# Finishing the last quarter of token block 1 on TensorE through PSUM, with the final statistics, adds and stores re-divided among the engines

A Trainium2 kernel in raw Bass, reviewed for correctness before it was run.

## The reference

~~~python
import jax, jax.numpy as jnp
from jax import lax
import numpy as np
D_MODEL = 2048
BATCH = 1
SEQ = 256
DEPTH = 1
CHUNK = 64
Q_BLOCK = 128
CONV_WIDTH = D_MODEL // 2
CONV_GROUPS = 8
CONV_K = 3
V_DIM = 128
N_HEADS = (D_MODEL - CONV_WIDTH) // V_DIM
QK_NOPE = 128
QK_ROPE = 64
Q_RANK = 768
KV_RANK = 512
ATTN_WIDTH = N_HEADS * V_DIM
MIX_WIDTH = CONV_WIDTH + ATTN_WIDTH
IN_WIDTH = 3 * CONV_WIDTH + Q_RANK + KV_RANK + QK_ROPE
D_FF = 4 * D_MODEL
ROPE_THETA = 10000.0
EPS = 1e-6
NEG_INF = -1e30
kernel_name = "hybrid_conv_mla_sandwich_block"
def rms_norm(x, g):
    x32 = x.astype(jnp.float32)
    y = x32 * lax.rsqrt(jnp.mean(x32 * x32, axis=-1, keepdims=True) + EPS)
    return (y * g.astype(jnp.float32)).astype(x.dtype)
def group_rms_norm(x, g, n_groups):
    b, s, w = x.shape
    y = rms_norm(x.reshape(b, s, n_groups, w // n_groups), g.reshape(n_groups, w // n_groups))
    return y.reshape(b, s, w)
def apply_rope(x, cos, sin):
    x32 = x.astype(jnp.float32)
    x1, x2 = jnp.split(x32, 2, axis=-1)
    return jnp.concatenate([x1 * cos - x2 * sin, x2 * cos + x1 * sin], axis=-1).astype(x.dtype)
def short_conv_causal(u, w):
    rhs = w[:, None, :].astype(u.dtype)
    return lax.conv_general_dilated(
        u, rhs, window_strides=(1,), padding=[(CONV_K - 1, 0)],
        dimension_numbers=("NWC", "WIO", "NWC"), feature_group_count=u.shape[-1])
def chunk_causal_mla(q_nope, q_rope, k_nope, k_rope, v):
    s_len = q_nope.shape[1]
    scale = (QK_NOPE + QK_ROPE) ** -0.5
    chunk_id = jnp.arange(s_len) // CHUNK
    outs = []
    for start in range(0, s_len, Q_BLOCK):
        end = start + Q_BLOCK
        s = (jnp.einsum("bqhd,bkhd->bhqk", q_nope[:, start:end], k_nope[:, :end],
                        preferred_element_type=jnp.float32)
             + jnp.einsum("bqhr,bkr->bhqk", q_rope[:, start:end], k_rope[:, :end],
                          preferred_element_type=jnp.float32)) * scale
        visible = chunk_id[None, :end] <= chunk_id[start:end, None]
        s = jnp.where(visible, s, NEG_INF)
        p = jax.nn.softmax(s, axis=-1).astype(v.dtype)
        outs.append(jnp.einsum("bhqk,bkhd->bqhd", p, v[:, :end]))
    return jnp.concatenate(outs, axis=1)
def hybrid_mixer(h, w_in, conv_w, q_norm_g, w_uq, kv_norm_g, w_ukv, conv_out_g, attn_out_g, w_o):
    b, s, _ = h.shape
    proj = h @ w_in
    cuts = np.cumsum([CONV_WIDTH, CONV_WIDTH, CONV_WIDTH, Q_RANK, KV_RANK]).tolist()
    u, gate_b, gate_c, c_q, c_kv, k_rope_raw = jnp.split(proj, cuts, axis=-1)
    y_conv = gate_b * short_conv_causal(gate_c * u, conv_w)
    y_conv = group_rms_norm(y_conv, conv_out_g, CONV_GROUPS)
    q = (rms_norm(c_q, q_norm_g) @ w_uq).reshape(b, s, N_HEADS, QK_NOPE + QK_ROPE)
    q_nope, q_rope = q[..., :QK_NOPE], q[..., QK_NOPE:]
    kv = (rms_norm(c_kv, kv_norm_g) @ w_ukv).reshape(b, s, N_HEADS, QK_NOPE + V_DIM)
    k_nope, v = kv[..., :QK_NOPE], kv[..., QK_NOPE:]
    pos = jnp.arange(s, dtype=jnp.float32)
    inv_freq = jnp.power(ROPE_THETA, -jnp.arange(0, QK_ROPE, 2, dtype=jnp.float32) / QK_ROPE)
    ang = pos[:, None] * inv_freq[None, :]
    cos, sin = jnp.cos(ang), jnp.sin(ang)
    q_rope = apply_rope(q_rope, cos[None, :, None, :], sin[None, :, None, :])
    k_rope = apply_rope(k_rope_raw, cos[None], sin[None])
    o = chunk_causal_mla(q_nope, q_rope, k_nope, k_rope, v)
    y_attn = group_rms_norm(o.reshape(b, s, ATTN_WIDTH), attn_out_g, N_HEADS)
    return jnp.concatenate([y_conv, y_attn], axis=-1) @ w_o
def setup_inputs(seed: int = 0) -> dict:
    key = jax.random.key(seed)
    ks = jax.random.split(key, 17)
    def w(k, shape, fan_in):
        return jax.random.normal(k, shape, jnp.float32) * (fan_in ** -0.5)
    def gain(k, n):
        return 1.0 + 0.05 * jax.random.normal(k, (DEPTH, n), jnp.float32)
    return {
        "x": jax.random.normal(ks[0], (BATCH, SEQ, D_MODEL), jnp.float32),
        "pre_mix_g": gain(ks[1], D_MODEL),
        "w_in": w(ks[2], (DEPTH, D_MODEL, IN_WIDTH), D_MODEL),
        "conv_w": w(ks[3], (DEPTH, CONV_K, CONV_WIDTH), CONV_K),
        "q_norm_g": gain(ks[4], Q_RANK),
        "w_uq": w(ks[5], (DEPTH, Q_RANK, N_HEADS * (QK_NOPE + QK_ROPE)), Q_RANK),
        "kv_norm_g": gain(ks[6], KV_RANK),
        "w_ukv": w(ks[7], (DEPTH, KV_RANK, N_HEADS * (QK_NOPE + V_DIM)), KV_RANK),
        "conv_out_g": gain(ks[8], CONV_WIDTH),
        "attn_out_g": gain(ks[9], ATTN_WIDTH),
        "w_o": w(ks[10], (DEPTH, MIX_WIDTH, D_MODEL), MIX_WIDTH),
        "post_mix_g": gain(ks[11], D_MODEL),
        "pre_mlp_g": gain(ks[12], D_MODEL),
        "w_up": w(ks[13], (DEPTH, D_MODEL, D_FF), D_MODEL),
        "w_down": w(ks[14], (DEPTH, D_FF, D_MODEL), D_FF),
        "post_mlp_g": gain(ks[15], D_MODEL),
    }
def reference(x, pre_mix_g, w_in, conv_w, q_norm_g, w_uq, kv_norm_g, w_ukv, conv_out_g,
              attn_out_g, w_o, post_mix_g, pre_mlp_g, w_up, w_down, post_mlp_g):
    for l in range(DEPTH):
        h = rms_norm(x, pre_mix_g[l])
        y = hybrid_mixer(h, w_in[l], conv_w[l], q_norm_g[l], w_uq[l], kv_norm_g[l], w_ukv[l],
                         conv_out_g[l], attn_out_g[l], w_o[l])
        x = x + rms_norm(y, post_mix_g[l])
        h = rms_norm(x, pre_mlp_g[l])
        m = jnp.square(jax.nn.relu(h @ w_up[l])) @ w_down[l]
        x = x + rms_norm(m, post_mlp_g[l])
    return x
_drawn_inputs = setup_inputs
def setup_inputs(seed=0):
    import zlib
    import numpy as np
    out = dict(_drawn_inputs(seed))
    spreads = {}
    factors = {}
    for name, (base, spread) in spreads.items():
        noise = np.random.default_rng([zlib.crc32(name.encode()), seed]).standard_normal(out[name].shape)
        drawn = base * np.exp(spread * noise) if base else spread * noise
        out[name] = __import__('jax').numpy.asarray(drawn.astype(out[name].dtype))
    for name, factor in factors.items():
        out[name] = (out[name] * factor).astype(out[name].dtype)
    return out
~~~

## The kernel before

This version passed the check below.

Parts that the change does not touch are left out, as marked.

~~~python
from contextlib import ExitStack
import concourse.bass as bass
from concourse import mybir
F32 = mybir.dt.float32
F32R = mybir.dt.float32r
ALU = mybir.AluOpType
ACT = mybir.ActivationFunctionType
AX_X = mybir.AxisListType.X
P = 128
SEQ = 256
TB = SEQ // P
D = 2048
CW = 1024
N_HEADS = 8
NOPE = 128
ROPE = 64
V_DIM = 128
Q_RANK = 768
KV_RANK = 512
D_FF = 8192
CHUNK = 64
BLK = 32
EPS = 1e-6
SCALE = float(NOPE + ROPE) ** -0.5
MASKED = -1e30
W = 512
KC = D // P
LAT = Q_RANK + KV_RANK + ROPE
LAT0 = 3 * CW
PAIRS = N_HEADS // 2
QW = 2 * (NOPE + ROPE)
FF_STRIPS = D_FF // W
WARM_UP = 10
XT_PARTS = [(0, 1), (1, 2)] + [(c, c + 2) for c in range(2, KC, 2)]
RAW = 4
AHEAD = 4
SINGLE = 8
A_SLOT = {FF_STRIPS - 2: 4, FF_STRIPS - 1: 8}
G_MIX, G_MLP, G_Q, G_KV, G_CONV, G_ATT = 0, 16, 32, 38, 42, 50
G_ROWS = G_ATT + N_HEADS
S_CONV, S_OUT = 3, 9
CONV_PARTS = "ucb" * 2
# ... lines 43 to 241 left out
def hybrid_block(nc, t, out):
    steps, tail, quads, batches = plan()
    BATCH = {(kind, i): n for n, (kind, i, _) in enumerate(batches)}
    NQ_TAIL = min(n for what, n, _ in tail if what == "mm")
    NQ_ALL = max(quads) + 1
    LOOP = range(2, FF_STRIPS - 2)
    NQ = NQ_TAIL - 8 * len(LOOP)
    assert NQ % RAW == 0 and (2 * NQ) % AHEAD == 0
    with ExitStack() as ctx:
        def sem(name):
            return ctx.enter_context(nc.semaphore(name))
        def tensor(stack, name, shape, dt=F32):
            return stack.enter_context(nc.sbuf_tensor(name, shape, dt))
# ... lines 255 to 285 left out
        KV_AT = 4
        with ExitStack() as mixer:
# ... lines 288 to 305 left out
            kqT = tensor(mixer, "kqT", [P, 4, 2, TB, 2, BLK])
            qrT_sb = tensor(mixer, "qrT_sb", [P, SEQ])
            probs = tensor(mixer, "probs", [P, 2, 3 * P])
            probsT = tensor(mixer, "probsT_sb", [P, 2, 3 * P])
            o_sb = tensor(mixer, "o_sb", [P, 2, TB, V_DIM])
            o_sq = tensor(mixer, "o_sq", [P, 2, TB, V_DIM])
            conv_w = tensor(mixer, "conv_w", [P, 3, W])
            blk = tensor(mixer, "blk", [P, 4, TB, 4, BLK])
        x_res = tensor(ctx, "x_res", [P, TB, D])
        g_post_mix = tensor(ctx, "g_post_mix", [P, D])
        acc = tensor(ctx, "acc", [P, TB, D])
        g_post_mlp = tensor(ctx, "g_post_mlp", [P, D])
        a_sb = tensor(ctx, "a_sb", [P, TB, W])
        a_blk = tensor(ctx, "a_blk", [P, 4, TB, 4, BLK])
        aT_raw = tensor(ctx, "aT_raw", [P, 4, TB, 4, BLK])
        gained = tensor(ctx, "gained", [P, TB, W])
        ps = ctx.enter_context(nc.psum_tensor("ps", [P, 8, W], F32))
        ident_landed, gains_landed = sem("ident_landed"), sem("gains_landed")
        w_chunk_landed = [sem(f"w_chunk_landed{c}") for c in range(SINGLE)]
        w_first_landed = {n: sem(f"w_first_landed{n}") for n in range(SINGLE // 4, RAW)}
        tables_landed = sem("tables_landed")
        x_landed = sem("x_landed")
        xT_landed = [sem(f"xT_landed{part}") for part in range(len(XT_PARTS))]
        raw_landed = [sem(f"raw_landed{i}") for i in range(RAW)]
        x_res_landed, g_mix_landed, g_mlp_landed = sem("x_res_landed"), sem("g_mix_landed"), sem("g_mlp_landed")
        out_landed = sem("out_landed")
        hi_ready, lo_ready, half_used = sem("hi_ready"), sem("lo_ready"), sem("half_used")
        chunk_hi_ready, chunk_lo_ready = sem("chunk_hi_ready"), sem("chunk_lo_ready")
        ones_ready = sem("ones_ready")
        xT_hi_ready, xT_lo_ready = sem("xT_hi_ready"), sem("xT_lo_ready")
        ss_x_ready, rstd_x_ready = sem("ss_x_ready"), sem("rstd_x_ready")
        strip_out_act, strip_out_dve = sem("strip_out_act"), sem("strip_out_dve")
# ... lines 338 to 361 left out
        x2_ready, hT_filled = sem("x2_ready"), sem("hT_filled")
        hT_hi_ready, hT_lo_ready = sem("hT_hi_ready"), sem("hT_lo_ready")
        ss_x2_ready, rstd_x2_ready = sem("ss_x2_ready"), sem("rstd_x2_ready")
        relu_ready, a_ready = sem("relu_ready"), sem("a_ready")
        a_turned, aT_landed = sem("a_turned"), sem("aT_landed")
        aT_hi_ready, aT_lo_ready = sem("aT_hi_ready"), sem("aT_lo_ready")
        acc_added = sem("acc_added")
        m_gained_pool = sem("m_gained_pool")
        m_squared, m_gained = sem("m_squared"), sem("m_gained")
        ss_m_ready, rstd_m_ready = sem("ss_m_ready"), sem("rstd_m_ready")
        m_block0_done, last_added, last_gained = sem("m_block0_done"), sem("last_added"), sem("last_gained")
        scaled_ready = sem("scaled_ready")
        y_scaled, x2_pool_ready = sem("y_scaled"), sem("x2_pool_ready")
        result_dve, result_pool = sem("result_dve"), sem("result_pool")
        m_partial_ready, std_m_ready, m_gained_late = sem("m_partial_ready"), sem("std_m_ready"), sem("m_gained_late")
        dve_own, pool_own = sem("dve_own"), sem("pool_own")
        w_in, w_uq, w_ukv, w_o, w_up, w_down = (t[n][0] for n in ("w_in", "w_uq", "w_ukv", "w_o", "w_up", "w_down"))
        x_dram = t["x"][0].rearrange("(b p) d -> p b d", p=P)
        out_dram = out[0].rearrange("(b p) d -> p b d", p=P)
        def rows(w, k0, nk, cols):
            return w[k0 * P:(k0 + nk) * P, cols].rearrange("(c p) n -> p c n", p=P)
        def quad_source(n):
            z = quads[n]
            if z["kind"] == "in":
                return rows(w_in, 4 * z["q"], 4, slice(z["col"], z["col"] + z["width"]))
            if z["kind"] == "kv":
                return rows(w_ukv, 0, 4, slice(z["p"] * W, (z["p"] + 1) * W))
            if z["kind"] == "q":
                return rows(w_uq, 3 * z["part"], 3, slice(z["p"] * QW, (z["p"] + 1) * QW))
            if z["kind"] == "out":
                return rows(w_o, 4 * z["q"], 4, slice(z["col"], z["col"] + W))
# ... lines 393 to 418 left out
        conv_rows = nc.dram_tensor("conv_rows", (2, 2 + SEQ, W), F32, kind="Internal").ap()
        mix_rows = nc.dram_tensor("mix_rows", (4, BLK, 4, 8 * BLK), F32, kind="Internal").ap()
# ... lines 421 to 423 left out
            return flat.rearrange("p (g b c i) -> p g b c i", g=4, b=TB, c=4)
        lat_landed = as_blocks(kqT.rearrange("p g e b h i -> p (g e b h i)"))
        o_landed = lat.rearrange("p b n -> p (b n)")[:, 0:4 * P].rearrange("p (g s i) -> p g s i", g=4, s=4)
        qT = lat.rearrange("p b n -> p (b n)")[:, 4 * P:8 * P].rearrange("p (b h n) -> p b h n", b=TB, h=2)
        def conv_landed(h):
            return as_blocks(b_sb[:, h].rearrange("p b n -> p (b n)"))
        def landing(kind, i):
            if kind == "kq":
                return kqT.rearrange("p g e b h i -> p g (e b h i)")
            if kind == "conv":
                return conv_landed(i).rearrange("p g b c i -> p g (b c i)")
            if kind == "o":
                return o_landed.rearrange("p g s i -> p g (s i)")
            return lat_landed.rearrange("p g b c i -> p g (b c i)")
        FRONT, REST = slice(0, 3 * W), slice(3 * W, D)
        STORES = [(0, FRONT), (0, REST), (1, slice(0, 2 * W)), (1, slice(2 * W, 3 * W)), (1, REST)]
        def m_add_index(what, q):
            return 2 * int(what[-1]) + q - 2
        X2_DVE = 4
        X2_POOL = (4, 5)
        def x2_block_part(a):
            return a // 2, a % 2
        def hT_parts(a):
            if a < X2_DVE:
                tb, q = x2_block_part(a)
                return [(4 * q + c, slice(tb * P, (tb + 1) * P), slice(c * P, (c + 1) * P)) for c in range(4)]
            return [(2 * a + c, slice(0, SEQ), slice(c * SEQ, (c + 1) * SEQ)) for c in range(2)]
        RESIDUAL_QUAD = min(n for n, z in quads.items() if z["kind"] == "out") + 11
        def turned(tile, at, tb):
            return tile[:, at:at + 4, tb * P:(tb + 1) * P].rearrange("p c (g i) -> p c g i", g=4)
        def blocked(tb):
            return aT_raw[:, :, tb].rearrange("p g c i -> p c g i")
# ... lines 456 to 472 left out
        def _(sp):
# ... lines 474 to 527 left out
            for n in range(RAW, NQ):
# ... lines 529 to 533 left out
                if n == 7:
                    sp.dma_start(ident[:], t["ident"]).then_inc(ident_landed, 16)
                    sp.dma_start(cos_t, t["cos"]).then_inc(tables_landed, 16)
                    sp.dma_start(sin_t, t["sin"]).then_inc(tables_landed, 16)
# ... lines 538 to 549 left out
                if n == RESIDUAL_QUAD + 2:
                    sp.dma_start(x_res[:], x_dram).then_inc(x_res_landed, 16)
            with sp.Fori(LOOP.start, LOOP.stop) as j:
                for i in range(8):
# ... lines 554 to 556 left out
                    else:
                        src = w_down[bass.ds((j - 1) * W, W), (i - 4) * W:(i - 3) * W].rearrange(
                            "(c p) n -> p c n", p=P)
                    load_quad(i % RAW, src)
                    if i == 2:
                        sp.wait_ge(aT_lo_ready, j - 1)
                        move_blocks(j)
            for n in range(NQ_TAIL, NQ_ALL):
                sp.wait_ge(lo_ready, 2 * (n - RAW) + 2)
                load_quad(n % RAW, quad_source(n))
                if n in (NQ_TAIL + 2, NQ_TAIL + 10, NQ_TAIL + 14):
                    j = FF_STRIPS - {2: 3, 10: 2, 14: 1}[n - NQ_TAIL]
                    sp.wait_ge(aT_lo_ready, j)
                    move_blocks(j + 1)
            sp.dma_start(g_post_mlp[:], t["post_mlp_g"].to_broadcast([P, D])).then_inc(g_mlp_landed, 16)
            done_by_dve = 0
            for tb, cols in STORES:
                if (tb, cols) == (0, REST):
                    sp.wait_ge(result_pool, 1)
                else:
                    done_by_dve += 1
                    sp.wait_ge(result_dve, done_by_dve)
                sp.dma_start(out_dram[:, tb, cols], x_res[:, tb, cols]).then_inc(out_landed, 16)
            sp.wait_ge(out_landed, 16 * len(STORES))
        @block.tensor
        def _(pe):
            def product(bank, width, lhs, k, wk, first, last, tbs=range(TB)):
                hi, lo = wk
                for tb in tbs:
                    dst = ps[:, bank + tb, 0:width]
                    x_hi, x_lo = blocks(lhs[0], k, tb), blocks(lhs[1], k, tb)
                    nc.tensor.matmul(dst, x_hi, hi, start=first, stop=False)
                    nc.tensor.matmul(dst, x_lo, hi, start=False, stop=False)
                    mm = nc.tensor.matmul(dst, x_hi, lo, start=False, stop=last)
                return mm
            def first_quads(k, wk):
                hi, lo = wk
                pe.wait_ge(hi_ready if k % 2 else chunk_hi_ready, k // 2 + 1)
                pe.wait_ge(xT_hi_ready, k + 1)
# ... lines 596 to 778 left out
                base = (j - LOOP.start) * 16 + 2 * NQ
                pe.wait_ge(relu_ready, j)
                for i in range(4):
                    for k in range(4):
                        if k % 2 == 0:
                            pe.wait_ge(lo_ready, base + (2 * i + k // 2 + 1))
                        mm = product(0, W, (xT_hi, xT_lo), 4 * i + k, chunk_of(i, k, W),
                                     i == 0 and k == 0, i == 3 and k == 3)
                        if k % 2:
                            mm.then_inc(half_used, 1)
                pe.wait_ge(aT_lo_ready, j)
                for i in range(4):
                    down_quad(i, base + (8 + 2 * i), (j - 1) * 4 + (i - 1))
            for what, a, b in tail:
                step(what, a, b)
        @block.scalar
        def _(act):
            def split_hi(slot, raw_slot, first, size, used, landed_sem, landed):
                if used is not None:
                    act.wait_ge(half_used, used)
                act.wait_ge(landed_sem, landed)
                nc.scalar.activation(w_hi[:, slot, 0:size], raw[:, raw_slot, first:first + size],
                                     ACT.Copy).then_inc(hi_ready, 1)
            def split_static(h):
                n = h // 2
                if n >= NQ_ALL:
                    return
                first, size = half_shape(h)
                landed = w_first_landed[n] if n in w_first_landed and h % 2 == 0 else raw_landed[n % RAW]
                split_hi(h % AHEAD, n % RAW, first, size, h - AHEAD + 1 if h >= AHEAD else None,
                         landed, 16 * (n // RAW + 1))
            def scaled_out(dst, bank, width, scale):
                for tb in range(TB):
                    ins = nc.scalar.activation(dst[tb], ps[:, bank + tb, 0:width], ACT.Copy,
# ... lines 813 to 819 left out
            def relu_out(j, done, bank=0):
# ... lines 821 to 823 left out
                ins.then_inc(relu_ready, 1)
            def hidden_hi(j, at=0, shifted=False):
                if shifted:
                    act.wait_ge(a_turned, 1)
# ... lines 828 to 839 left out
            def step(what, a, b):
# ... lines 841 to 850 left out
                elif what == "xT":
# ... lines 852 to 854 left out
                    nc.scalar.activation(xT_hi[:, a], xT_raw[:, a], ACT.Copy,
                                         scale=gains[:, G_MIX + a:G_MIX + a + 1]).then_inc(xT_hi_ready, 1)
                elif what == "x_stats":
                    act.wait_ge(x_landed, 32)
# ... lines 859 to 928 left out
                elif what == "probsT" and b == 1:
                    act.wait_ge(probsT_filled, 2 * a + 2)
                    if a:
                        act.wait_ge(pv_done, a)
                    nc.scalar.activation(probsT[:, 1], ps[:, 7, 0:3 * P], ACT.Copy).then_inc(probsT1_ready, 1)
                elif what == "o_split":
                    act.wait_ge(blk_landed, landed(("o", a)))
# ... lines 936 to 994 left out
                elif what == "y_block":
# ... lines 996 to 1004 left out
                    nc.scalar.activation(std_y[:, a:a + 1], ss_strip[:, a, 3:4], ACT.Sqrt, scale=1.0 / D,
                                         bias=mean_sq[:, 3 + a, 0:1]).then_inc(std_y_ready, 1)
                elif what == "h_split":
                    act.wait_ge(hT_filled, a + 1)
# ... lines 1009 to 1012 left out
                elif what == "x2_stats":
                    act.wait_ge(x2_ready, X2_DVE + 2)
                    act.wait_ge(x2_pool_ready, len(X2_POOL))
                    for tb in range(TB):
                        nc.scalar.activation(acc[:, tb], x_res[:, tb], ACT.Square,
# ... lines 1018 to 1025 left out
                elif what == "m_square":
                    act.wait_ge(acc_added, 4 * FF_STRIPS + a - 3)
                    if a:
                        act.wait_ge(m_squared, a)
                    for tb in range(TB):
                        ins = nc.scalar.activation(a_sb[:, tb], acc[:, tb, a * W:(a + 1) * W], ACT.Square,
                                                   accum_out=ss_strip[:, tb, a:a + 1])
                    ins.then_inc(m_squared, 1)
                elif what.startswith("m_add"):
                    tb, i = int(what[-1]), m_add_index(what, a)
                    act.wait_ge(last_added, i + 1)
                    act.wait_ge(m_squared, 2 + i)
                    nc.scalar.activation(a_sb[:, tb], acc[:, tb, a * W:(a + 1) * W], ACT.Square,
                                         accum_out=ss_strip[:, tb, a:a + 1]).then_inc(m_squared, 1)
                    if a == 3:
                        act.wait_ge(m_squared, 2 + i + 1)
                        act.wait_ge(m_partial_ready, tb + 1)
                        nc.scalar.activation(std_m[:, tb:tb + 1], ss_strip[:, tb, 3:4], ACT.Sqrt, scale=1.0 / D,
                                             bias=mean_sq[:, 6 + tb, 0:1]).then_inc(std_m_ready, 1)
                        if tb == 0:
                            act.wait_ge(rstd_m_ready, 1)
                            act.wait_ge(last_gained, 1)
                            nc.scalar.activation(a_sb[:, 0], gained[:, 0], ACT.Copy,
                                                 scale=rstd_m[:, 0:1]).then_inc(scaled_ready, 1)
            for what, a, b in steps:
                step(what, a, b)
            with act.Fori(LOOP.start, LOOP.stop) as j:
                base = (j - LOOP.start) * 16 + 2 * NQ
                for i in range(16):
                    if i == 7:
                        relu_out(j, base + 8)
                    slot = (i + AHEAD) // 2 % RAW
                    split_hi(i % AHEAD, slot, (i % 2) * 2 * W, 2 * W, base + (i + 1), raw_landed[slot],
                             (j - LOOP.start) * 32 + 16 * ((2 * NQ + i + AHEAD) // (2 * RAW) + 1))
                hidden_hi(j)
            for what, a, b in tail:
                step(what, a, b)
        @block.vector
        def _(dve):
            def own(ins):
# ... lines 1066 to 1078 left out
            def gained_lo(hi, lo, bank, gain):
# ... lines 1080 to 1083 left out
                return ins
            def hidden_lo(j, at=0):
                dve.wait_ge(aT_hi_ready, j + 1)
                for tb in range(TB):
# ... lines 1088 to 1120 left out
            def first_down(i, done):
                dve.wait_ge(half_used, done)
                dve.wait_ge(ss_x2_ready, 2)
                bank = 4 + 2 * (i % 2)
                nc.vector.tensor_copy(acc[:, :, i * W:(i + 1) * W], ps[:, bank:bank + 2]).then_inc(acc_added, 1)
            def add_down(i, done, added):
                dve.wait_ge(half_used, done)
                dve.wait_ge(acc_added, added)
                m = acc[:, :, i * W:(i + 1) * W]
                bank = 4 + 2 * (i % 2)
                nc.vector.tensor_tensor(m, m, ps[:, bank:bank + 2], ALU.add).then_inc(acc_added, 1)
            def finish(tb, cols, src):
                dve.wait_ge(rstd_m_ready, tb + 1)
                nc.vector.scalar_tensor_tensor(
                    out=x_res[:, tb, cols], in0=src, scalar=rstd_m[:, tb:tb + 1],
                    in1=x_res[:, tb, cols], op0=ALU.mult, op1=ALU.add).then_inc(result_dve, 1)
            def step(what, a, b):
                if what in ("mm", "mm_b1"):
# ... lines 1139 to 1148 left out
                elif what == "xT":
# ... lines 1150 to 1153 left out
                    nc.vector.scalar_tensor_tensor(
                        out=xT_lo[:, a], in0=xT_raw[:, a], scalar=gains[:, G_MIX + a:G_MIX + a + 1],
                        in1=f32(xT_hi[:, a]), op0=ALU.mult, op1=ALU.subtract).then_inc(xT_lo_ready, 1)
                elif what == "lat_turn":
                    dve.wait_ge(strip_out_act, a + 1)
# ... lines 1159 to 1193 left out
                elif what == "krT":
                    dve.wait_ge(krT_filled, 1)
                    nc.vector.tensor_copy(krT[:], ps[:, 6, 0:SEQ]).then_inc(krT_ready, 1)
                elif what == "kv_out":
                    dve.wait_ge(half_used, 2 * b + 2)
# ... lines 1199 to 1204 left out
                elif what == "qrT":
                    dve.wait_ge(qrT_filled, a + 1)
                    nc.vector.tensor_copy(qrT_sb[:], ps[:, 4, 0:SEQ]).then_inc(qrT_ready, 1)
                elif what == "scores":
                    i, bank = 2 * a + b, (6, 7)[b]
# ... lines 1210 to 1217 left out
                    nc.vector.tensor_scalar(neg_max[:, s:s + 2], row_max[:, s:s + 2], -SCALE, None,
                                            ALU.mult).then_inc(neg_max_ready, 1)
                elif what == "probsT" and b == 0:
                    dve.wait_ge(probsT_filled, 2 * a + 1)
# ... lines 1222 to 1224 left out
                elif what == "pv":
# ... lines 1226 to 1230 left out
                    nc.vector.tensor_tensor(o_sb.rearrange("p h b n -> p (h b) n"),
                                            ps[:, 6].rearrange("p (s n) -> p s n", n=V_DIM),
                                            inv_sum[:].unsqueeze(2).to_broadcast([P, 4, V_DIM]),
                                            ALU.mult).then_inc(o_ready, 1)
                elif what == "o_squares":
                    dve.wait_ge(o_sq_ready, a + 1)
                    nc.vector.reduce_sum(ss_o[:], o_sq.rearrange("p h b n -> p (h b) n"), AX_X
                                         ).then_inc(ss_o_ready, 1)
                elif what == "o_norm":
                    dve.wait_ge(rstd_o_ready, a + 1)
                    o = o_sb.rearrange("p h b n -> p (h b) n")
                    nc.vector.tensor_tensor(o, o, rstd_o[:].unsqueeze(2).to_broadcast([P, 4, V_DIM]),
                                            ALU.mult).then_inc(o_normed, 1)
                elif what == "conv_out" and CONV_PARTS[a] == "c":
                    dve.wait_ge(half_used, 2 * b + 2)
# ... lines 1246 to 1284 left out
                elif what == "y_out":
                    dve.wait_ge(half_used, 2 * b + 2)
                    dve.wait_ge(g_mix_landed, 16)
                    for tb in (1, 0):
                        if tb == 0:
                            dve.wait_ge(y_squared, 2 * a + 1)
                        nc.vector.tensor_tensor(
                            acc[:, tb, a * W:(a + 1) * W], ps[:, y_bank(a) + tb],
                            g_post_mix[:, a * W:(a + 1) * W], ALU.mult).then_inc(y_out, 1)
                elif what == "y_partial":
                    dve.wait_ge(y_squared, 6)
                    nc.vector.reduce_sum(ss_row[:], ss_strip[:, :, 0:3], AX_X).then_inc(ss_y_ready, 1)
                elif what == "y_block":
                    dve.wait_ge(std_y_ready, a + 1)
                    nc.vector.reciprocal(rstd_row[:, a:a + 1], std_y[:, a:a + 1]).then_inc(rstd_y_ready, 1)
                elif what == "y_last":
                    dve.wait_ge(y_squared, 7 + a)
                    nc.vector.tensor_tensor(acc[:, a, 3 * W:], ps[:, y_bank(3) + a],
                                            g_post_mix[:, 3 * W:], ALU.mult).then_inc(y_out, 1)
                elif what == "x2" and a not in X2_POOL:
                    parts = [x2_block_part(a)] if a < X2_DVE else [(0, 3), (1, 3)]
# ... lines 1306 to 1308 left out
                    for tb, q in parts:
                        cols = slice(q * W, (q + 1) * W)
                        nc.vector.scalar_tensor_tensor(
                            out=x_res[:, tb, cols], in0=acc[:, tb, cols], scalar=rstd_row[:, tb:tb + 1],
                            in1=x_res[:, tb, cols], op0=ALU.mult, op1=ALU.add).then_inc(x2_ready, 1)
                elif what == "h_split":
                    dve.wait_ge(hT_hi_ready, a + 1)
# ... lines 1316 to 1332 left out
                elif what.startswith("m_add"):
# ... lines 1334 to 1336 left out
                        dve.wait_ge(acc_added, 4 * FF_STRIPS - 2)
                    if tb == 0:
                        dve.wait_ge(m_block0_done, i + 1)
                    else:
                        dve.wait_ge(half_used, 2 * b + 2)
                    m = acc[:, tb, a * W:(a + 1) * W]
                    nc.vector.tensor_tensor(m, m, ps[:, 4 + 2 * (a % 2) + tb], ALU.add).then_inc(last_added, 1)
                    if a == 2:
                        if tb == 1:
                            dve.wait_ge(m_gained_pool, 4)
                            dve.wait_ge(m_gained, 1)
                            finish(0, FRONT, acc[:, 0, FRONT])
                        dve.wait_ge(m_squared, 3 + i)
                        nc.vector.reduce_sum(ss_row[:, tb:tb + 1], ss_strip[:, tb, 0:3], AX_X
                                             ).then_inc(ss_m_ready, 1)
                        if tb == 0:
                            nc.vector.tensor_tensor(m, m, g_post_mlp[:, 2 * W:3 * W], ALU.mult).then_inc(m_gained, 1)
                    else:
                        dve.wait_ge(last_added, i + 1)
                        nc.vector.tensor_tensor(gained[:, tb], m, g_post_mlp[:, 3 * W:], ALU.mult
                                                ).then_inc(last_gained, 1)
                        dve.wait_ge(std_m_ready, tb + 1)
                        nc.vector.reciprocal(rstd_m[:, tb:tb + 1], std_m[:, tb:tb + 1]).then_inc(rstd_m_ready, 1)
                        if tb == 1:
                            finish(1, slice(0, 2 * W), acc[:, 1, 0:2 * W])
                            dve.wait_ge(m_gained_late, 1)
                            finish(1, slice(2 * W, 3 * W), acc[:, 1, 2 * W:3 * W])
                            dve.wait_ge(last_gained, 2)
                            finish(1, REST, gained[:, 1])
            for what, a, b in steps:
                step(what, a, b)
            with dve.Fori(LOOP.start, LOOP.stop) as j:
                base = (j - LOOP.start) * 16 + 2 * NQ
                for i in range(16):
                    if i >= 8 and i % 2:
                        add_down((i - 9) // 2, base + (i + 1), (j - 1) * 4 + (i - 9) // 2)
                    split_lo(i % AHEAD, (i + AHEAD) // 2 % RAW, (i % 2) * 2 * W, 2 * W,
                             base + (i + AHEAD + 1))
                    if i == 9:
                        turn_blocks(j, (j - 1) * 256)
                hidden_lo(j)
            for what, a, b in tail:
                step(what, a, b)
        @block.gpsimd
        def _(pool):
            def own(ins):
                own.count += 1
                ins.then_inc(pool_own, 1)
                pool.wait_ge(pool_own, own.count)
            own.count = 0
            def rstd(dst, ss, parts, ready, norm):
# ... lines 1388 to 1393 left out
            def scale_y(tb, q):
                pool.wait_ge(y_out, 6)
                cols = slice(q * W, (q + 1) * W)
                nc.gpsimd.tensor_scalar(acc[:, tb, cols], acc[:, tb, cols], rstd_row[:, tb:tb + 1], None,
                                        ALU.mult).then_inc(y_scaled, 1)
            def rotate(src, cos, sin, dsts, ready):
                n = src.shape[1]
# ... lines 1401 to 1408 left out
            def square(j):
                pool.wait_ge(relu_ready, j + 1)
                a = a_sb.rearrange("p b n -> p (b n)")
                nc.gpsimd.tensor_tensor(a, a, a, ALU.mult).then_inc(a_ready, 1)
            nc.gpsimd.memset(blk[0:2], 0.0).then_inc(zeros_ready, 1)
            nc.gpsimd.memset(ones[:], 1.0).then_inc(ones_ready, 1)
            own(nc.gpsimd.memset(neg_half[:], -0.5))
            def step(what, a, b):
                if what == "x_stats":
                    pool.wait_ge(ss_x_ready, 2)
                    rstd(rstd_x, ss_x, [(slice(0, 2), D)], rstd_x_ready, 0)
                elif what == "rotatedate":
                    pool.wait_ge(tables_landed, 32)
                    pool.wait_ge(strip_out_act, 3)
                    rotate(lat[:, :, Q_RANK + KV_RANK:LAT], cos_t[:, :, 0:ROPE], sin_t[:, :, 0:ROPE],
                           [rotated[:, :, 0], rotated[:, :, 1]], kr_ready)
                    pool.wait_ge(ss_lat_ready, 4)
                    rstd(rstd_lat, ss_lat, [(slice(0, 2), Q_RANK), (slice(2, 4), KV_RANK)], rstd_lat_ready, 1)
                elif what == "q_out":
                    pool.wait_ge(q_ready, a + 1)
                    if a:
                        pool.wait_ge(qrT_filled, a)
                    for tb in range(TB):
                        if a or tb:
                            pool.wait_ge(q_rope_ready, 4 * a + 2 * tb)
                        else:
                            pool.wait_ge(krT_filled, 1)
                        rotate(q_sb[:, tb].rearrange("p (h n) -> p h n", h=2)[:, :, NOPE:],
                               cos_t[:, tb].rearrange("p (h n) -> p h n", h=2),
                               sin_t[:, tb].rearrange("p (h n) -> p h n", h=2), [rotated[:, tb]], q_rope_ready)
                elif what == "pv":
                    pool.wait_ge(o_ready, a + 1)
                    if a:
                        pool.wait_ge(ss_o_ready, a)
                    nc.gpsimd.tensor_tensor(o_sq.rearrange("p h b n -> p (h b n)"),
                                            o_sb.rearrange("p h b n -> p (h b n)"),
                                            o_sb.rearrange("p h b n -> p (h b n)"), ALU.mult
                                            ).then_inc(o_sq_ready, 1)
                elif what == "o_squares":
                    pool.wait_ge(ss_o_ready, a + 1)
                    if a:
                        pool.wait_ge(rstd_o_ready, a)
                    rstd(rstd_o, ss_o, [(slice(0, 4), V_DIM)], rstd_o_ready, 2)
                elif what == "conv_stats":
                    pool.wait_ge(ss_c_ready, a + 1)
                    if a:
                        pool.wait_ge(conv_scaled, a)
                    rstd(rstd_c, ss_c, [(slice(0, 8), P)], rstd_c_ready, 8)
                elif what == "y_partial":
                    pool.wait_ge(ss_y_ready, 1)
                    for tb in range(TB):
                        nc.gpsimd.tensor_scalar(mean_sq[:, 3 + tb, 0:1], ss_row[:, tb:tb + 1], 1.0 / D, EPS,
                                                ALU.mult, ALU.add).then_inc(y_mean_ready, 1)
                elif what == "y_block" and a == 0:
                    pool.wait_ge(rstd_y_ready, 1)
                    scale_y(0, 2)
                elif what == "x2_stats":
                    pool.wait_ge(ss_x2_ready, 2)
                    rstd(rstd_x2, ss_x, [(slice(0, 2), D)], rstd_x2_ready, 5)
                elif what == "x2" and a in X2_POOL:
                    if a == X2_POOL[0]:
                        pool.wait_ge(rstd_y_ready, 2)
                        scale_y(1, 2)
                    pool.wait_ge(y_scaled, 2)
                    pool.wait_ge(x_res_landed, 16)
                    cols = slice(a * SEQ, (a + 1) * SEQ)
                    nc.gpsimd.tensor_tensor(x_res[:, :, cols], x_res[:, :, cols], acc[:, :, cols], ALU.add
                                            ).then_inc(x2_pool_ready, 1)
                elif what == "relu":
                    square(a)
                elif what == "m_square":
                    pool.wait_ge(m_squared, a + 1)
                    pool.wait_ge(g_mlp_landed, 16)
                    cols = slice(a * W, (a + 1) * W)
                    for tb in range(TB):
                        nc.gpsimd.tensor_tensor(acc[:, tb, cols], acc[:, tb, cols], g_post_mlp[:, cols], ALU.mult
                                                ).then_inc(m_gained_pool, 1)
                elif what.startswith("m_add"):
                    tb, i = int(what[-1]), m_add_index(what, a)
                    if a == 2:
                        pool.wait_ge(ss_m_ready, tb + 1)
                        nc.gpsimd.tensor_scalar(mean_sq[:, 6 + tb, 0:1], ss_row[:, tb:tb + 1], 1.0 / D, EPS,
                                                ALU.mult, ALU.add).then_inc(m_partial_ready, 1)
                        if tb == 1:
                            pool.wait_ge(m_squared, 3 + i)
                            m = acc[:, 1, 2 * W:3 * W]
                            nc.gpsimd.tensor_tensor(m, m, g_post_mlp[:, 2 * W:3 * W], ALU.mult
                                                    ).then_inc(m_gained_late, 1)
                    elif tb == 0:
                        pool.wait_ge(scaled_ready, 1)
                        nc.gpsimd.tensor_tensor(x_res[:, 0, REST], x_res[:, 0, REST], a_sb[:, 0], ALU.add
                                                ).then_inc(result_pool, 1)
            for what, a, b in steps:
                step(what, a, b)
            with pool.Fori(LOOP.start, LOOP.stop) as j:
                square(j)
            for what, a, b in tail:
                step(what, a, b)
_INS = ["x", "pre_mix_g", "w_in", "conv_w", "q_norm_g", "w_uq", "kv_norm_g", "w_ukv", "conv_out_g",
        "attn_out_g", "w_o", "post_mix_g", "pre_mlp_g", "w_up", "w_down", "post_mlp_g"]
ROPE_THETA = 10000.0
def rope_tables():
    import numpy as np
    inv_freq = np.power(np.float32(ROPE_THETA), -np.arange(0, ROPE, 2, dtype=np.float32) / np.float32(ROPE))
    ang = np.arange(SEQ, dtype=np.float32)[:, None] * inv_freq.astype(np.float32)[None, :]
    cos, sin = np.cos(ang).astype(np.float32), np.sin(ang).astype(np.float32)
    tables = [np.concatenate([cos, cos, cos, cos], 1), np.concatenate([sin, -sin, sin, -sin], 1)]
# ... lines 1516 to 1520 left out
def kernel(**inputs):
# ... lines 1522 to 1532 left out
    t = {name[3:]: nc.dram_tensor(name, a.shape, mybir.dt.from_np(a.dtype), kind="ExternalInput").ap()
         for name, a in arrays.items()}
    out = nc.dram_tensor("out_dram", (1, SEQ, D), F32, kind="ExternalOutput").ap()
# ... lines 1536 to 1539 left out
~~~

## The change

The change shortens the end of the kernel. For the last 512 columns of token block 1, TensorE preloads the residual into PSUM through the identity, then adds `gained` through a diagonal matrix holding `rstd_m`, in two halves so that ScalarE can copy out the first while the second is computed. The mean-square step moves from GpSimd to VectorE, which saves a hop between engines. VectorE finishes the other three quarters in separate pieces, and ScalarE issues the last stores of both blocks.

~~~diff
--- before.py
+++ after.py
@@ -318,8 +318,9 @@
         a_sb = tensor(ctx, "a_sb", [P, TB, W])
         a_blk = tensor(ctx, "a_blk", [P, 4, TB, 4, BLK])
         aT_raw = tensor(ctx, "aT_raw", [P, 4, TB, 4, BLK])
         gained = tensor(ctx, "gained", [P, TB, W])
+        diag = tensor(ctx, "diag", [P, P])
         ps = ctx.enter_context(nc.psum_tensor("ps", [P, 8, W], F32))
         ident_landed, gains_landed = sem("ident_landed"), sem("gains_landed")
         w_chunk_landed = [sem(f"w_chunk_landed{c}") for c in range(SINGLE)]
         w_first_landed = {n: sem(f"w_first_landed{n}") for n in range(SINGLE // 4, RAW)}
@@ -373,8 +374,9 @@
         scaled_ready = sem("scaled_ready")
         y_scaled, x2_pool_ready = sem("y_scaled"), sem("x2_pool_ready")
         result_dve, result_pool = sem("result_dve"), sem("result_pool")
         m_partial_ready, std_m_ready, m_gained_late = sem("m_partial_ready"), sem("std_m_ready"), sem("m_gained_late")
+        diag_ready, last_done, last_ready = sem("diag_ready"), sem("last_done"), sem("last_ready")
         dve_own, pool_own = sem("dve_own"), sem("pool_own")
         w_in, w_uq, w_ukv, w_o, w_up, w_down = (t[n][0] for n in ("w_in", "w_uq", "w_ukv", "w_o", "w_up", "w_down"))
         x_dram = t["x"][0].rearrange("(b p) d -> p b d", p=P)
         out_dram = out[0].rearrange("(b p) d -> p b d", p=P)
@@ -435,9 +437,9 @@
             if kind == "o":
                 return o_landed.rearrange("p g s i -> p g (s i)")
             return lat_landed.rearrange("p g b c i -> p g (b c i)")
         FRONT, REST = slice(0, 3 * W), slice(3 * W, D)
-        STORES = [(0, FRONT), (0, REST), (1, slice(0, 2 * W)), (1, slice(2 * W, 3 * W)), (1, REST)]
+        STORES = [(0, FRONT)] + [(1, slice(q * W, (q + 1) * W)) for q in range(3)]
         def m_add_index(what, q):
             return 2 * int(what[-1]) + q - 2
         X2_DVE = 4
         X2_POOL = (4, 5)
@@ -568,17 +570,12 @@
                     j = FF_STRIPS - {2: 3, 10: 2, 14: 1}[n - NQ_TAIL]
                     sp.wait_ge(aT_lo_ready, j)
                     move_blocks(j + 1)
             sp.dma_start(g_post_mlp[:], t["post_mlp_g"].to_broadcast([P, D])).then_inc(g_mlp_landed, 16)
-            done_by_dve = 0
-            for tb, cols in STORES:
-                if (tb, cols) == (0, REST):
-                    sp.wait_ge(result_pool, 1)
-                else:
-                    done_by_dve += 1
-                    sp.wait_ge(result_dve, done_by_dve)
+            for n, (tb, cols) in enumerate(STORES):
+                sp.wait_ge(result_dve, n + 1)
                 sp.dma_start(out_dram[:, tb, cols], x_res[:, tb, cols]).then_inc(out_landed, 16)
-            sp.wait_ge(out_landed, 16 * len(STORES))
+            sp.wait_ge(out_landed, 16 * (len(STORES) + 2))
         @block.tensor
         def _(pe):
             def product(bank, width, lhs, k, wk, first, last, tbs=range(TB)):
                 hi, lo = wk
@@ -790,8 +787,18 @@
                 for i in range(4):
                     down_quad(i, base + (8 + 2 * i), (j - 1) * 4 + (i - 1))
             for what, a, b in tail:
                 step(what, a, b)
+            halves = [slice(h * SEQ, (h + 1) * SEQ) for h in range(2)]
+            for at in halves:
+                cols = slice(3 * W + at.start, 3 * W + at.stop)
+                nc.tensor.matmul(ps[:, 0, at], ident[:], x_res[:, 1, cols], start=True, stop=False,
+                                 skip_group_check=True)
+            pe.wait_ge(diag_ready, 1)
+            pe.wait_ge(last_gained, 2)
+            for at in halves:
+                nc.tensor.matmul(ps[:, 0, at], diag[:], gained[:, 1, at], start=False, stop=True,
+                                 skip_group_check=True).then_inc(last_done, 1)
         @block.scalar
         def _(act):
             def split_hi(slot, raw_slot, first, size, used, landed_sem, landed):
                 if used is not None:
@@ -1046,8 +1053,20 @@
                             act.wait_ge(rstd_m_ready, 1)
                             act.wait_ge(last_gained, 1)
                             nc.scalar.activation(a_sb[:, 0], gained[:, 0], ACT.Copy,
                                                  scale=rstd_m[:, 0:1]).then_inc(scaled_ready, 1)
+                        else:
+                            act.wait_ge(rstd_m_ready, 2)
+                            nc.scalar.activation(diag[:], ident[:], ACT.Copy, scale=rstd_m[:, 1:2]
+                                                 ).then_inc(diag_ready, 1)
+                            act.wait_ge(result_pool, 1)
+                            act.dma_start(out_dram[:, 0, REST], x_res[:, 0, REST]).then_inc(out_landed, 16)
+                            for h in range(2):
+                                act.wait_ge(last_done, h + 1)
+                                nc.scalar.activation(x_res[:, 1, 3 * W + h * SEQ:3 * W + (h + 1) * SEQ],
+                                                     ps[:, 0, h * SEQ:(h + 1) * SEQ], ACT.Copy).then_inc(last_ready, 1)
+                            act.wait_ge(last_ready, 2)
+                            act.dma_start(out_dram[:, 1, REST], x_res[:, 1, REST]).then_inc(out_landed, 16)
             for what, a, b in steps:
                 step(what, a, b)
             with act.Fori(LOOP.start, LOOP.stop) as j:
                 base = (j - LOOP.start) * 16 + 2 * NQ
@@ -1348,8 +1367,11 @@
                             finish(0, FRONT, acc[:, 0, FRONT])
                         dve.wait_ge(m_squared, 3 + i)
                         nc.vector.reduce_sum(ss_row[:, tb:tb + 1], ss_strip[:, tb, 0:3], AX_X
                                              ).then_inc(ss_m_ready, 1)
+                        dve.wait_ge(ss_m_ready, tb + 1)
+                        nc.vector.tensor_scalar(mean_sq[:, 6 + tb, 0:1], ss_row[:, tb:tb + 1], 1.0 / D, EPS,
+                                                ALU.mult, ALU.add).then_inc(m_partial_ready, 1)
                         if tb == 0:
                             nc.vector.tensor_tensor(m, m, g_post_mlp[:, 2 * W:3 * W], ALU.mult).then_inc(m_gained, 1)
                     else:
                         dve.wait_ge(last_added, i + 1)
@@ -1357,13 +1379,13 @@
                                                 ).then_inc(last_gained, 1)
                         dve.wait_ge(std_m_ready, tb + 1)
                         nc.vector.reciprocal(rstd_m[:, tb:tb + 1], std_m[:, tb:tb + 1]).then_inc(rstd_m_ready, 1)
                         if tb == 1:
-                            finish(1, slice(0, 2 * W), acc[:, 1, 0:2 * W])
-                            dve.wait_ge(m_gained_late, 1)
-                            finish(1, slice(2 * W, 3 * W), acc[:, 1, 2 * W:3 * W])
-                            dve.wait_ge(last_gained, 2)
-                            finish(1, REST, gained[:, 1])
+                            for q in range(3):
+                                if q == 2:
+                                    dve.wait_ge(m_gained_late, 1)
+                                cols = slice(q * W, (q + 1) * W)
+                                finish(1, cols, acc[:, 1, cols])
             for what, a, b in steps:
                 step(what, a, b)
             with dve.Fori(LOOP.start, LOOP.stop) as j:
                 base = (j - LOOP.start) * 16 + 2 * NQ
@@ -1484,18 +1506,14 @@
                         nc.gpsimd.tensor_tensor(acc[:, tb, cols], acc[:, tb, cols], g_post_mlp[:, cols], ALU.mult
                                                 ).then_inc(m_gained_pool, 1)
                 elif what.startswith("m_add"):
                     tb, i = int(what[-1]), m_add_index(what, a)
-                    if a == 2:
-                        pool.wait_ge(ss_m_ready, tb + 1)
-                        nc.gpsimd.tensor_scalar(mean_sq[:, 6 + tb, 0:1], ss_row[:, tb:tb + 1], 1.0 / D, EPS,
-                                                ALU.mult, ALU.add).then_inc(m_partial_ready, 1)
-                        if tb == 1:
-                            pool.wait_ge(m_squared, 3 + i)
-                            m = acc[:, 1, 2 * W:3 * W]
-                            nc.gpsimd.tensor_tensor(m, m, g_post_mlp[:, 2 * W:3 * W], ALU.mult
-                                                    ).then_inc(m_gained_late, 1)
-                    elif tb == 0:
+                    if (tb, a) == (1, 2):
+                        pool.wait_ge(m_squared, 3 + i)
+                        m = acc[:, 1, 2 * W:3 * W]
+                        nc.gpsimd.tensor_tensor(m, m, g_post_mlp[:, 2 * W:3 * W], ALU.mult
+                                                ).then_inc(m_gained_late, 1)
+                    elif (tb, a) == (1, 3):
                         pool.wait_ge(scaled_ready, 1)
                         nc.gpsimd.tensor_tensor(x_res[:, 0, REST], x_res[:, 0, REST], a_sb[:, 0], ALU.add
                                                 ).then_inc(result_pool, 1)
             for what, a, b in steps:
~~~

## The check

The check is the build for the chip, then a run in the instruction-level simulator with its race detector on. The run must end, and the outputs must be finite and agree with the reference within bounds. The ways it can end:

A. it passes
B. a data race: two accesses to the same memory (SBUF, PSUM or DRAM) that nothing orders, a PSUM bank conflict among them
C. a semaphore race: a wait that different increments can meet, or an increment or clear that is not ordered with a wait and can change what the wait sees
D. deadlock or hang: instructions wait on each other for ever, whether the build finds the cycle, the simulator stops, or the run times out
E. NaN or inf turns up in an output or on the way
F. wrong values: finite, but they differ from the reference by more than the check allows
G. a read of memory that was never written or still holds another tile's data, or an access out of bounds
H. the build refuses the kernel: no space, an operand or instruction that the hardware rules do not allow, or a check of the builder such as low-precision accumulation
I. the chip stops the program with an error

## The review, before the run

**Store and semaphore counts.**
- `result_dve` gets one increment from `finish(0, FRONT, ...)` and three from the `q` loop. `STORES` has four entries and SP waits for `n + 1`, so 1 to 4 match.
- `out_landed` gets four DMAs from SP and two from ScalarE. The final wait is `16 * (len(STORES) + 2)` = 96, which is right.
- `diag_ready`, `result_pool`, `last_done` (2) and `last_ready` (2) all meet their waits.

**Deadlock.** PE waits for `diag_ready` and `last_gained >= 2`. ScalarE makes `diag` after `rstd_m_ready >= 2`, which VectorE produces without needing PE's new work. GpSimd's `result_pool` needs `scaled_ready`, raised earlier in ScalarE's order. There is no cycle.

**Moved statistics.** VectorE waits on its own `ss_m_ready` at `tb + 1` before reading `ss_row`. ScalarE still waits on `m_partial_ready`. GpSimd's late multiply waits for `m_squared >= 5`, after ScalarE's square of that quarter, and `finish` for `q == 2` waits on `m_gained_late`. These are safe.

**SBUF.**
- PE reads `x_res[:, 1, REST]`, last written in the `x2` step, long before.
- VectorE's finishes touch only columns 0 to 1535 of block 1.
- ScalarE overwrites each half after `last_done`, which follows both PE reads of `x_res` in order.
- `gained[:, 1]` is covered by `last_gained >= 2`, and `diag` by `diag_ready`.
- `a_sb[:, 0]` is not rewritten before GpSimd's later add.
- `diag` costs 512 bytes per partition. The full allocation is not visible, so a small space risk remains.

**Earlier use of bank 0.** The up projection's relu reads it. The chain from `relu_ready` through `a_ready`, `a_turned` and `aT_landed` to `aT_lo_ready` orders those reads before PE's last down products, so the preload is safe.

**The new traffic inside bank 0 deserves the least trust.** `ps` is `[P, 8, W]` in fp32 with `W = 512`, so `ps[:, 0]` is one whole 2 KiB bank. Both halves, 0:256 and 256:512, lie in it, on all four quadrants.

The second loop increments `last_done` after each half. ScalarE waits `act.wait_ge(last_done, h + 1)` and, for `h = 0`, reads `ps[:, 0, 0:SEQ]` after one increment. PE does not wait for that read before it writes `ps[:, 0, 256:512]` with the second diag matmul. Nothing orders this PE write against the ScalarE read.

The Trainium skill's PSUM page says two engines on one bank and quadrant collide even at disjoint columns. An fp32 matmul of 256 columns directly follows the first, so real overlap is likely too. The older code seems to avoid this: `y_out` waits on `y_squared` before VectorE reads a bank. Waiting for `last_done >= 2` before the first copy, or using two banks, would remove the conflict.

**Written-bits, a second fault in the same place.** The preload issues `start=True` on half 0, then `start=True` on half 1. The same page says a starting matmul clears the bits of the whole bank on the quadrants it writes. The second start therefore clears half 0's bits. The diag matmul with `start=False` then overwrites half 0 and adds only in half 1. Output columns 1536:1792 of block 1 would lose their residual, an error of order 1. `skip_group_check=True` silences the group check but does not change the bits.

**Which comes first.** The bank conflict arises during the simulated run, under the race detector. The lost residual shows only when the outputs are compared. If the detector looked only at overlapping bytes, the wrong values would be the result instead.

**Other points.** The fp32 identity and diagonal products have the right orientation and dtypes. Every operand is written before it is read.

Chances: A 4, B 56, C 1, D 1, E 1, F 33, G 1, H 3, I 0.

Forecast: B

## The result

The version failed with a data race.

~~~text
PsumBankConflict: PSUM bank conflict (core 0): Activation READ(ps) and the earlier PE WRITE(ps) both use PSUM bank 0, partitions 0-31, and nothing orders them: the earlier instruction is PE instruction #4700 and engine Activation is only synchronized with PE instructions through #4699. Two engines may not access one 2048-byte PSUM bank within the same 32-partition quadrant at the same time, reads included and whether or not their bytes overlap (here partitions 0-127 on PE and 0-127 on Activation): the bank is one single-ported RAM per partition and the hardware does not arbitrate. On trn2 the NEFF runs to completion and NRT reports TRAINIUM_NC_ERROR_TYPE_PSUM_COLLISION (NRT_EXEC_COMPLETED_WITH_ERR, code 1004), a colliding read can return corrupted data and a colliding Activation or DVE write is mostly dropped; measured for every pairing of a PE write, an Activation read or write and a DVE read or write in one block, clean across quadrants and across banks. Order the two with a semaphore wait, or put them on different banks. (neuron-cc's scheduler fences such pairs, in a pass concourse does not run; Tile serializes the accesses to each PSUM bank.)
Prior Instruction I-3597 :  PE Matmult out=[dt.float32@ps_set+256:[[4096, 128], [1, 256]]] in=[dt.float32@gained_set+768:[[1024, 128], [1, 256]], dt.float32@diag_set:[[128, 128], [1, 128]]] start_tensor_calc=False stop_tensor_calc=True tile_size=(128, 128) tile_position=(0, 0)  update:S[last_done]++1
Current Instruction I-4652 : ACT Activation wait:S[last_done]>=1 out=[dt.float32@x_res_set+3584:[[4096, 128], [1, 256]]] in=[dt.float32@ps_set:[[4096, 128], [1, 256]], 0, 1, 0] func=ActivationFunctionType.Copy  update:S[last_ready]++1
~~~

## The repair

A later version passed the same check. Against the failing version:

~~~diff
--- before.py
+++ after.py
@@ -783,27 +783,26 @@
                                      i == 0 and k == 0, i == 3 and k == 3)
                         if k % 2:
                             mm.then_inc(half_used, 1)
                 pe.wait_ge(aT_lo_ready, j)
                 for i in range(4):
                     down_quad(i, base + (8 + 2 * i), (j - 1) * 4 + (i - 1))
             for what, a, b in tail:
                 step(what, a, b)
             halves = [slice(h * SEQ, (h + 1) * SEQ) for h in range(2)]
-            for at in halves:
+            for h, at in enumerate(halves):
                 cols = slice(3 * W + at.start, 3 * W + at.stop)
-                nc.tensor.matmul(ps[:, 0, at], ident[:], x_res[:, 1, cols], start=True, stop=False,
-                                 skip_group_check=True)
+                nc.tensor.matmul(ps[:, h, at], ident[:], x_res[:, 1, cols], start=True, stop=False)
             pe.wait_ge(diag_ready, 1)
             pe.wait_ge(last_gained, 2)
-            for at in halves:
-                nc.tensor.matmul(ps[:, 0, at], diag[:], gained[:, 1, at], start=False, stop=True,
-                                 skip_group_check=True).then_inc(last_done, 1)
+            for h, at in enumerate(halves):
+                nc.tensor.matmul(ps[:, h, at], diag[:], gained[:, 1, at], start=False, stop=True
+                                 ).then_inc(last_done, 1)
         @block.scalar
         def _(act):
             def split_hi(slot, raw_slot, first, size, used, landed_sem, landed):
                 if used is not None:
                     act.wait_ge(half_used, used)
                 act.wait_ge(landed_sem, landed)
                 nc.scalar.activation(w_hi[:, slot, 0:size], raw[:, raw_slot, first:first + size],
                                      ACT.Copy).then_inc(hi_ready, 1)
             def split_static(h):
@@ -1057,19 +1056,19 @@
                         else:
                             act.wait_ge(rstd_m_ready, 2)
                             nc.scalar.activation(diag[:], ident[:], ACT.Copy, scale=rstd_m[:, 1:2]
                                                  ).then_inc(diag_ready, 1)
                             act.wait_ge(result_pool, 1)
                             act.dma_start(out_dram[:, 0, REST], x_res[:, 0, REST]).then_inc(out_landed, 16)
                             for h in range(2):
                                 act.wait_ge(last_done, h + 1)
                                 nc.scalar.activation(x_res[:, 1, 3 * W + h * SEQ:3 * W + (h + 1) * SEQ],
-                                                     ps[:, 0, h * SEQ:(h + 1) * SEQ], ACT.Copy).then_inc(last_ready, 1)
+                                                     ps[:, h, h * SEQ:(h + 1) * SEQ], ACT.Copy).then_inc(last_ready, 1)
                             act.wait_ge(last_ready, 2)
                             act.dma_start(out_dram[:, 1, REST], x_res[:, 1, REST]).then_inc(out_landed, 16)
             for what, a, b in steps:
                 step(what, a, b)
             with act.Fori(LOOP.start, LOOP.stop) as j:
                 base = (j - LOOP.start) * 16 + 2 * NQ
                 for i in range(16):
                     if i == 7:
                         relu_out(j, base + 8)
~~~

## Which parts matter

Each of these was run through the same check:

- only the part of the repair at lines 792 to 800 (from `for at in halves:`) of the failing version: gave wrong values ("output 0 (1, 256, 2048): relative error 3.250e-01 (under 2e-2 is asked for); farthest at (0, 221, 2011): -5.944801330566406 for 3.658543586730957")
- only the part of the repair at lines 1066 to 1066 (from `ps[:, 0, h * SEQ:(h + 1) * SEQ], ACT.Copy).then_inc(last_ready, 1)`) of the failing version: failed with a data race, as before

## Why

The fault is that both halves of the final product share one PSUM bank while a reader takes them one at a time. `ps` is `[P, 8, W]` in fp32 with `W = 512`, so `ps[:, 0]` is one whole 2048-byte bank. The halves 0:256 and 256:512 both lie in it, on all 128 partitions.

The order of events is:

1. PE issues the diag matmul into `ps[:, 0, 0:256]`, and its completion raises `last_done` to 1.
2. PE goes straight on to the diag matmul into `ps[:, 0, 256:512]`. No wait stands between the two trips of the loop.
3. ScalarE, at `act.wait_ge(last_done, h + 1)` with `h = 0`, is released by the first increment and reads `ps[:, 0, 0:256]`.

Steps 2 and 3 are unordered. The tool's addresses name this pair. The prior write goes to `ps_set+256` and reads `gained_set+768`, which is 512 + 256, so it is the second half of `gained[:, 1]`. The current read starts at `ps_set`, waits for `S[last_done]>=1`, and writes `x_res_set+3584`, which is 2048 + 1536, the first half of the last quarter. ScalarE is synchronised through PE #4699 and the write is #4700, so it is one instruction short. The bytes are disjoint, but the conflict is judged by bank and quadrant.

The repair puts half `h` in bank `h`, on the PE side (`ps[:, h, at]`) and in ScalarE's source (`ps[:, h, h * SEQ:(h + 1) * SEQ]`). ScalarE then reads bank 0 while PE writes bank 1, so the conflict is removed rather than hidden.

Both parts are needed, and the partial runs show it:

- **ScalarE's line alone.** The race stays as before, because PE still writes both halves into bank 0 while the first copy reads it.
- **PE's part alone.** The race is gone, but the values are wrong. The second copy still reads `ps[:, 0, 256:512]`, which the closing matmuls no longer write. The farthest error, (0, 221, 2011), fits: token 221 is in block 1, and column 2011 is in 1792:2048, bank 0 column 475. What old data stood there is not shown.

Within the PE part, the new bank index does the work. The repair also drops `skip_group_check=True`. No run separates that from the bank index.

There is a second fault in the same lines, which the failing run stopped too early to show. The second preload's `start=True` hits the same bank and quadrants as the first. By the Trainium skill's PSUM page, a starting matmul clears the written-bits of the whole bank there, so half 0's bits are clear when its `start=False` diag matmul arrives. That matmul would then overwrite the residual instead of adding to it, in columns 1536:1792 of block 1. Separate banks cure this too.

Making ScalarE wait for `last_done >= 2` before the first copy would order the race, but by that page it would leave the residual lost (not run). No run isolates the written-bit fault. The wrong values of the PE-only part come from the other half and are not evidence for it.

## On a chip

Yes, it would do harm. The tool message and the skill's PSUM page both say that a PE write meeting a ScalarE read on one bank and quadrant makes the run end with status 1004, and that the read can return wrong data even where the bytes are disjoint. By the same page, the second start in the shared bank would also lose the residual in half 0 without any error; no run shows that part.

## The review in hindsight

The review forecast B and named the exact pair: the second diag matmul against ScalarE's first copy. The deciding step was "PE does not wait for that read before it writes `ps[:, 0, 256:512]`". It was joined to the size of `ps[:, 0]` as one bank and to the rule that disjoint columns still collide.

It also found the cleared written-bits and placed them after the race, because values are compared only at the end. That kept it from choosing F. The runs confirm the race; they do not test the written-bit claim.

One point is loose. The review offers "Waiting for `last_done >= 2` before the first copy, or using two banks" as equal ways to remove the conflict. That holds for the conflict alone. By the review's own next paragraph, the wait would leave half 0 without its residual, so of the two ways it names, the separate banks answer both findings and the wait does not. The review did not draw that consequence.

## What to carry to other kernels

When a PSUM result is split into column pieces so that a reader can start early, work out which 2 KiB bank each piece is in. A piece must not be written by PE while another engine reads its neighbour in the same bank and quadrant, so check that a wait orders the two, or that each piece has its own bank on both the writing and the reading side. Check `start=True` the same way: by the PSUM page, a second start in one bank and quadrant clears the bits of a group still open there, so a fix that only adds a wait may leave wrong sums.
